# A change to a kernel

A Trainium2 kernel in raw Bass. Each change is traced through the code before it is run; then its result is given, and at the end why.

## The inputs

From the reference program:

~~~python
D_MODEL = 1024
BATCH = 1
SEQ = 1024
DEPTH = 1
D_PLE = 256
GLA_HEADS = 4
GLA_DK = 64
GLA_DV = 128
GLA_KEY = GLA_HEADS * GLA_DK
GLA_VAL = GLA_HEADS * GLA_DV
GLA_GATE_RANK = 16
GLA_GATE_NORM = 16.0
GLA_CHUNK = 64
POOL_WINDOWS = (2, 4, 8, 16)
POOL_GROUPS = len(POOL_WINDOWS)
POOL_WIDTH = D_MODEL - GLA_VAL
POOL_GC = POOL_WIDTH // POOL_GROUPS
D_MIX = GLA_VAL + POOL_WIDTH
D_IN = 2 * GLA_KEY + 2 * GLA_VAL + GLA_GATE_RANK + POOL_WIDTH
D_FF = ((8 * D_MODEL + 3 * 256 - 1) // (3 * 256)) * 256
EPS = 1e-6
kernel_name = "hybrid_gla_multiscale_pool_block"
_drawn_inputs = setup_inputs
def setup_inputs(seed: int = 0) -> dict:
    key = jax.random.key(seed)
    ks = jax.random.split(key, 20)
    f32 = jnp.float32
    def nrm(k, shape, fan_in):
        return jax.random.normal(k, shape, f32) * (fan_in ** -0.5)
    def gain(k, shape):
        return 1.0 + 0.02 * jax.random.normal(k, shape, f32)
    return {
        "x": jax.random.normal(ks[0], (BATCH, SEQ, D_MODEL), f32),
        "p": jax.random.normal(ks[1], (DEPTH, BATCH, SEQ, D_PLE), f32),
        "ln_mix": gain(ks[2], (DEPTH, D_MODEL)),
        "w_in": nrm(ks[3], (DEPTH, D_MODEL, D_IN), D_MODEL),
        "w_gate_lr": nrm(ks[4], (DEPTH, GLA_GATE_RANK, GLA_KEY), GLA_GATE_RANK),
        "b_gate": 0.1 * jax.random.normal(ks[5], (DEPTH, GLA_KEY), f32),
        "gla_norm": gain(ks[6], (DEPTH, GLA_DV)),
        "w_pool": nrm(ks[7], (DEPTH, POOL_GROUPS, POOL_GC, POOL_GC), POOL_GC),
        "pool_scale": gain(ks[8], (DEPTH, POOL_WIDTH)),
        "w_out": nrm(ks[9], (DEPTH, D_MIX, D_MODEL), D_MIX),
        "ln_ffn": gain(ks[10], (DEPTH, D_MODEL)),
        "w_ffn_gate": nrm(ks[11], (DEPTH, D_MODEL, D_FF), D_MODEL),
        "w_ffn_up": nrm(ks[12], (DEPTH, D_MODEL, D_FF), D_MODEL),
        "w_ffn_down": nrm(ks[13], (DEPTH, D_FF, D_MODEL), D_FF),
        "ln_ple": gain(ks[14], (DEPTH, D_MODEL)),
        "w_ple_gate": nrm(ks[15], (DEPTH, D_MODEL, D_MODEL), D_MODEL),
        "w_ple_proj": nrm(ks[16], (DEPTH, D_PLE, D_MODEL), D_PLE),
        "ln_final": gain(ks[17], (D_MODEL,)),
    }
def setup_inputs(seed=0):
    import zlib
    import numpy as np
    out = dict(_drawn_inputs(seed))
    spreads = {}
    factors = {'ln_mix': 3.132,
     'b_gate': 3.434,
     'gla_norm': 66.372,
     'pool_scale': 59.291,
     'ln_ffn': 13.971,
     'ln_ple': 200.0,
     'ln_final': 23.755,
     'w_ple_gate': 24.136,
     'p': 8.0,
     'w_ple_proj': 8.0}
    for name, (base, spread) in spreads.items():
        noise = np.random.default_rng([zlib.crc32(name.encode()), seed]).standard_normal(out[name].shape)
        drawn = base * np.exp(spread * noise) if base else spread * noise
        out[name] = __import__('jax').numpy.asarray(drawn.astype(out[name].dtype))
    for name, factor in factors.items():
        out[name] = (out[name] * factor).astype(out[name].dtype)
    return out
~~~

## The kernel

This version passes the check below. Parts that the changes do not touch are left out, as marked.

~~~python
from contextlib import ExitStack
import concourse.bass as bass
from concourse import mybir
F32 = mybir.dt.float32
F32R = mybir.dt.float32r
U32 = mybir.dt.uint32
ALU = mybir.AluOpType
ACT = mybir.ActivationFunctionType
P = 128
T = 1024
D = 1024
KT = D // P
TC = 512
# ... lines 14 to 16 left out
HEADS, DK, DV = 4, 64, 128
KEY, VAL = HEADS * DK, HEADS * DV
KP = KEY // P
# ... lines 20 to 22 left out
BW = 256
BT = BW // P
WINDOWS = (2, 4, 8, 16)
NG = len(WINDOWS)
HK = KT // 2
# ... lines 28 to 30 left out
LEVELS = (64, 32, 16, 8, 4, 2, 1)
NEAR = len(LEVELS) - 1
GROUPS = FF // BW
KB = 1024
# ... lines 35 to 39 left out
NB = len(BLOCKS_IN)
# ... lines 41 to 76 left out
def hybrid_block(nc, x_t, p_t, gains_in, w_in, w_gate_lr, b_gate, w_pool, w_out, w_ffn_gate, w_ffn_up,
                 w_ffn_down, w_ple_gate, w_ple_proj, consts, out):
    ctx = ExitStack()
    with ctx:
        A0 = 2 * KB
        B0, H0, W0, S0 = A0 + 64 * KB, A0 + 128 * KB, A0 + 160 * KB, A0 + 208 * KB
        def at(name, shape, offset, dt=F32):
            return nc.alloc_sbuf_tensor_at(name, shape, dt, offset=offset)
        a_hi = at("a_hi", [P, KT, T], A0, F32R)
        a_lo = at("a_lo", [P, KT, T], A0 + 32 * KB, F32R)
        mix_hi = at("mix_hi", [P, KT, T], A0, F32R)
        mix_lo = at("mix_lo", [P, KT, T], A0 + 32 * KB, F32R)
        def operand(name, offset):
            return at(name + "_hi", [P, HK, TC], offset, F32R), at(name + "_lo", [P, HK, TC], offset + 8 * KB, F32R)
        t2_hi, t2_lo = operand("t2", A0)
        t3_hi, t3_lo = operand("t3", A0 + 16 * KB)
        t4_hi, t4_lo = operand("t4", A0 + 32 * KB)
        f12 = at("f12", [P, HK, TC], A0 + 16 * KB)
# ... lines 95 to 102 stand in the diff
        end_lo = at("end_lo", [P, BT, T], A0 + 32 * KB, F32R)
        ple_t = at("ple_t", [P, 2, TC], A0 + 48 * KB)
        g_raw = [at(f"g_raw{s}", [P, KT * BW], A0 + o * KB) for s, o in enumerate((0, 40))]
        g_hi = [at(f"g_hi{s}", [P, KT * BW], A0 + o * KB, F32R) for s, o in enumerate((8, 24))]
        g_lo = [at(f"g_lo{s}", [P, KT * BW], A0 + o * KB, F32R) for s, o in enumerate((16, 32))]
        z = at("z", [P, 16, T], B0)
        pre = at("pre", [P, NCH, KEY], B0 + 48 * KB)
        soft = at("soft", [P, NCH, KEY], B0 + 56 * KB)
# ... lines 111 to 133 left out
        slot_at = [W0, W0 + 24 * KB]
        w_raw = [at(f"w_raw{s}", [P, KT * BW], o) for s, o in enumerate(slot_at)]
        w_hi = [at(f"w_hi{s}", [P, KT * BW], o + 8 * KB, F32R) for s, o in enumerate(slot_at)]
        w_lo = [at(f"w_lo{s}", [P, KT * BW], o + 16 * KB, F32R) for s, o in enumerate(slot_at)]
        ring_at = [W0 + (34 + 4 * s if s < 3 else 4 * s - 12) * KB for s in range(RING)]
        r_hi = [at(f"r_hi{s}", [P, EW], o, F32R) for s, o in enumerate(ring_at)]
        r_lo = [at(f"r_lo{s}", [P, EW], o + 2 * KB, F32R) for s, o in enumerate(ring_at)]
        raw_a = at("raw_a", [P, HK, BW], W0 + 24 * KB)
        raw_b = at("raw_b", [P, HK, BW], W0 + 28 * KB)
        raw_d = at("raw_d", [P, BT, D // 2], W0 + 12 * KB)
        s1_sum = at("s1_sum", [P, HK, P], W0 + 32 * KB)
# ... lines 145 to 150 stand in the diff
        p_lo = at("p_lo", [P, PLE // P, T], W0 + 16 * KB, F32R)
        pp_raw = at("pp_raw", [P, 2 * BW], W0 + 12 * KB)
        pp_hi = at("pp_hi", [P, 2 * BW], W0 + 14 * KB, F32R)
        pp_lo = at("pp_lo", [P, 2 * BW], W0 + 32 * KB, F32R)
        small = [S0]
        def sm(name, shape, dt=F32):
            t = at(name, shape, small[0], dt)
            n = 4
            for d in shape[1:]:
# ... lines 160 to 165 stand in the diff
        gains_all = sm("gains_all", [P, 4 * KT + NG + 1])
        gains = gains_all[:, 0:4 * KT].rearrange("p (n k) -> p n k", k=KT)
        g_pool, g_gla = gains_all[:, 4 * KT:4 * KT + NG], gains_all[:, 4 * KT + NG:4 * KT + NG + 1]
        stat = sm("stat", [P, 4, KT])
        head_ones = sm("head_ones", [P, 2])
        o_stat = sm("o_stat", [P, 3, NCH * HEADS])
        squares_at = small[0]
        squares = at("squares", [P, 2, TC], squares_at)
# ... lines 174 to 178 left out
        assert small[0] <= squares_at + 4 * KB
        small[0] = squares_at + 4 * KB
        o_sq = at("o_sq", [P, 2, TC], small[0])
        sums = sm("sums", [P, T])
        gate_c = at("gate_c", [P, BT, T], squares_at)
        assert small[0] <= nc.sbuf_usable_end, small[0]
        pb = [ctx.enter_context(nc.psum_tensor(f"pb{i}", [P, TC], F32)) for i in range(8)]
        def sem(name):
            return ctx.enter_context(nc.semaphore(name))
        class Ring:
            def __init__(self, name, first):
                self.filled, self.drained, self.first = sem(name + "_filled"), sem(name + "_drained"), first
            def bank(self, n):
                return pb[self.first + n % 4]
# ... lines 193 to 197 left out
        U_OUT = u_in(NB)
        U_PLE = U_OUT + 16
        F_NORM1, F_NORM2 = 0, F_MIX_END
        F_DOWN = F_NORM2 + 3
        F_NORM3 = F_DOWN + 16 * GROUPS
        F_NORM4 = F_NORM3 + NORM_FILLS
        proj, aux = Ring("proj", 0), Ring("aux", 4)
        BANK_X, BANK_W, BANK_Y, BANK_V = (proj.bank(U_OUT + 12 + j) for j in range(4))
        SWAPPED = (BANK_X, BANK_V), (BANK_V, BANK_X)
        OPEN_X, OPEN_W, OPEN_V = (BANK_X, BANK_V), (BANK_W, aux.bank(F_NORM2 + 3)), BANK_Y
        w_landed = [sem(f"w_landed{s}") for s in range(2)]
# ... lines 209 to 214 stand in the diff
        gate_scaled, up_scaled = sem("gate_scaled"), sem("up_scaled")
        g_landed = [sem(f"g_landed{s}") for s in range(2)]
        g_hi_ready = [sem(f"g_hi_ready{s}") for s in range(2)]
        g_lo_ready = [sem(f"g_lo_ready{s}") for s in range(2)]
        pp_landed, pp_hi_ready, pp_lo_ready = sem("pp_landed"), sem("pp_hi_ready"), sem("pp_lo_ready")
        x_landed = [sem(f"x_landed{n}") for n in range(16)]
        small_landed, ident_landed, gate_w_landed, mixer_landed, p_landed = (
            sem("small_landed"), sem("ident_landed"), sem("gate_w_landed"), sem("mixer_landed"), sem("p_landed"))
        x_back, out_stored = [sem(f"x_back{k}") for k in range(KT)], sem("out_stored")
        ones_ready, gl_zero = sem("ones_ready"), sem("gl_zero")
        key_landed, key_hi, key_lo = [sem(f"key_landed{p}") for p in range(4)], sem("key_hi"), sem("key_lo")
        query_lo = sem("query_lo")
        lr_zero, lr_landed, lr_ready = sem("lr_zero"), sem("lr_landed"), sem("lr_ready")
        x_hi_done, x_lo_done, x_sq, x_sum = sem("x_hi_done"), sem("x_lo_done"), sem("x_sq"), sem("x_sum")
        root_ready, recip_ready, diag_ready = sem("root_ready"), sem("recip_ready"), sem("diag_ready")
        soft_ready, log_ready, last_ready = sem("soft_ready"), sem("log_ready"), sem("last_ready")
        diff_ready, exp_ready, scaled_ready, exp_b_ready, q_ready = (
            sem("diff_ready"), sem("exp_ready"), sem("scaled_ready"), sem("exp_b_ready"), sem("q_ready"))
        qk_ready, diag_part, near_ready, near_part = (
            sem("qk_ready"), sem("diag_part"), sem("near_ready"), sem("near_part"))
        kv_step, silu_ready = sem("kv_step"), sem("silu_ready")
        window_step, window_ready, pooled_ready = sem("window_step"), sem("window_ready"), sem("pooled_ready")
        y_hi, y_lo = sem("y_hi"), sem("y_lo")
        o_squared, o_var, o_root, o_recip, o_scaled, o_hi, o_lo = (
            sem("o_squared"), sem("o_var"), sem("o_root"), sem("o_recip"), sem("o_scaled"), sem("o_hi"), sem("o_lo"))
        f_hi_done, f_lo_done, f_sq, f_sum = sem("f_hi_done"), sem("f_lo_done"), sem("f_sq"), sem("f_sum")
        gate_silu, gu_ready, gu_hi_ready, gu_lo_ready = (
            sem("gate_silu"), sem("gu_ready"), sem("gu_hi_ready"), sem("gu_lo_ready"))
        e_hi_done, e_lo_done, e_sq, e_sum = sem("e_hi_done"), sem("e_lo_done"), sem("e_sq"), sem("e_sum")
        p_hi_done, p_lo_done, ple_sig, h_final, y_sq, y_sum, h_gained, y_first, y_second = (
            sem("p_hi_done"), sem("p_lo_done"), sem("ple_sig"), sem("h_final"), sem("y_sq"), sem("y_sum"), sem("h_gained"),
            sem("y_first"), sem("y_second"))
# ... lines 247 to 256 left out
        def both(c):
            return slice(c * TC, (c + 1) * TC)
        def slot_of(b):
            return b % 2, (b - 2) // 2
        KEY_PIECE = KT * BW // 4
        def key_piece(p):
            return slice(p * KEY_PIECE, (p + 1) * KEY_PIECE)
        def first_entry(mat):
            return D_FIRST + 18 * (mat // 2 - 1) + 9 * (mat % 2)
        OPENING = [(0, 0), (0, 1), (0, 2), (0, 3), (1, 0), (1, 1), (1, 2), (1, 3),
                   (0, 4), (0, 5), (0, 6), (1, 4), (1, 5), (1, 6)]
        OPEN_AT = {key: e for e, key in enumerate(OPENING)}
        D_FIRST = 14
        END = D_FIRST + 18 * (GROUPS - 1)
        N_PROD = 7 * 2 * GROUPS
        N_C = 4 * 2 * GROUPS
        a11, a21 = raw_a[:, :, 0:P], raw_a[:, :, P:2 * P]
# ... lines 274 to 282 stand in the diff
            return raw_d[:, :, (j % 2) * BW:(j % 2 + 1) * BW]
        def down_weights(e):
            return r_hi[e % RING][:].rearrange("p (k n) -> p k n", k=BT), r_lo[e % RING][:].rearrange("p (k n) -> p k n", k=BT)
        def f_place(m, c):
            hi, lo = {(0, 0): (b11_hi, b11_lo), (0, 1): (t1_hi, t1_lo), (1, 0): (b21_hi, b21_lo),
                      (1, 1): (b22_hi, b22_lo)}[m // HK, c]
            return hi[:, m % HK, :], lo[:, m % HK, :]
        @block.sync
        def _(sp):
            def load(s, n, dst, src):
                if not (isinstance(n, int) and n == 0):
                    sp.wait_ge(w_lo_ready[s], n)
                sp.dma_start(dst, src).then_inc(w_landed[s], 16)
            def block_load(b):
                s, n = slot_of(b)
                if b == 3:
                    sp.wait_ge(key_lo, 4)
# ... lines 300 to 304 left out
            sp.dma_start(gains_all[:], gains_in).then_inc(small_landed, 16)
            for n in range(16):
                k, c = n % KT, n // KT
                sp.dma_start(h[:, k, both(c)], x_t[k][:, both(c)]).then_inc(x_landed[n], 16)
# ... lines 309 to 312 left out
                if n == 7:
                    sp.dma_start(lr_raw[:], w_in[:, BLOCK_AT[0]:BLOCK_AT[1]].rearrange("p (k n) -> p k n", k=KT)
                                 ).then_inc(lr_landed, 16)
                    sp.dma_start(ident[:], consts[:, 0:P]).then_inc(ident_landed, 16)
            block_load(2)
            sp.dma_start(tri[:], consts[:, P:2 * P]).then_inc(gate_w_landed, 16)
            sp.wait_ge(gl_zero, 1)
            for g in range(4):
                sp.dma_start(w_gl[32 * g:32 * g + RANK, :], w_gate_lr[0]).then_inc(gate_w_landed, 16)
            sp.dma_start(bias[:], b_gate.broadcast_to([P, KEY])).then_inc(gate_w_landed, 16)
            sp.wait_ge(x_sum, 14)
# ... lines 324 to 326 left out
            sp.dma_start(inv_t[:], consts[:, 2 * P + nm:]).then_inc(mixer_landed, 16)
            sp.dma_start(w_pl[:], w_pool[0].rearrange("g c d -> c g d")).then_inc(mixer_landed, 16)
            for b in range(3, NB + 2):
                block_load(b)
            def residual(k):
                sp.dma_start(h[:, k, :], x_t[k]).then_inc(x_back[k], 16)
            sp.wait_ge(aux.filled, FILL["o", 7] + 1)
            for k in range(KT // 2):
                residual(k)
            sp.wait_ge(o_scaled, 8)
            sp.wait_ge(aux.filled, F_MIX_END)
# ... lines 338 to 341 left out
            def matrix_half(w, i, half, dst, landed, free):
                sp.wait_ge(*free)
                sp.dma_start(dst[:], w[i][:, half * HK * BW:(half + 1) * HK * BW].rearrange("p (k n) -> p k n", k=HK)
                             ).then_inc(landed, 16)
            def down_half(i, half, free):
                sp.wait_ge(*free)
                sp.dma_start(raw_d[:], w_ffn_down[i].rearrange("p (k n) -> p k n", k=BT)[:, :, half * (D // 2):(half + 1) * (D // 2)]
# ... lines 349 to 357 stand in the diff
                down_half(i - 1, 0, (ent_lo, first_entry(2 * i)) if i > 1 else (proj.filled, U_OUT + 16))
                matrix_half(w_ffn_up, i, 0, raw_a, a_landed, (ent_lo, first_entry(2 * i) + 7))
                matrix_half(w_ffn_up, i, 1, raw_b, b_landed, (ent_lo, first_entry(2 * i) + 6))
                down_half(i - 1, 1, (ent_lo, first_entry(2 * i) + 9))
            down_half(GROUPS - 1, 0, (ent_lo, END))
            down_half(GROUPS - 1, 1, (ent_lo, END + 2))
            def gate_load(b):
                sp.dma_start(g_raw[b % 2][:], w_ple_gate[b]).then_inc(g_landed[b % 2], 16)
            def proj_load(b):
                sp.dma_start(pp_raw[:], w_ple_proj[b]).then_inc(pp_landed, 16)
            sp.wait_ge(prod_done, N_PROD)
            gate_load(0)
            gate_load(1)
            sp.wait_ge(ent_lo, END + 4)
            sp.dma_start(p_raw[:], p_t.rearrange("k p t -> p k t")).then_inc(p_landed, 16)
            proj_load(0)
            for b in range(1, 4):
                if b < 3:
                    sp.wait_ge(g_lo_ready[(b + 1) % 2], 1)
                    gate_load(b + 1)
                sp.wait_ge(pp_lo_ready, b)
                proj_load(b)
            for c, normed in enumerate((y_first, y_second)):
                for k in range(KT):
                    sp.wait_ge(normed, k + 1)
                    sp.dma_start(out[k][:, both(c)], h[:, k, both(c)]).then_inc(out_stored, 16)
            sp.wait_ge(out_stored, 16 * NC * KT)
        @block.gpsimd
        def _(pool):
            def lo_half(s, n, size):
                pool.wait_ge(w_hi_ready[s], n + 1)
                nc.gpsimd.tensor_tensor(w_lo[s][:, 0:size], w_raw[s][:, 0:size], w_hi[s][:, 0:size].bitcast(F32),
                                        ALU.subtract).then_inc(w_lo_ready[s], 1)
# ... lines 391 to 401 left out
            def windowed(g):
# ... lines 403 to 406 left out
                for d in range(g + 1):
                    sh, dst = 1 << d, window[:, d % 2, :]
                    if d:
                        joined()
                    nc.gpsimd.tensor_tensor(dst[:, sh:T], src[:, sh:T], src[:, 0:T - sh], ALU.add).then_inc(window_step, 1)
                    nc.gpsimd.tensor_copy(dst[:, 0:sh], src[:, 0:sh]).then_inc(window_step, 1)
# ... lines 413 to 436 left out
            for c in range(NC):
                pool.wait_ge(y_hi, c + 1)
                nc.gpsimd.tensor_tensor(mix_lo[:, HEADS:KT, both(c)], z[:, Z_U:Z_U + NG, both(c)],
                                        mix_hi[:, HEADS:KT, both(c)].bitcast(F32), ALU.subtract).then_inc(y_lo, 1)
            for b in range(NB + 1, NB + 4):
                block_lo(b)
            def entry_lo(first, q, src):
                pool.wait_ge(ent_hi, first + (q + 1))
                kts = src.shape[1]
                nc.gpsimd.tensor_tensor(r_lo[q % RING][:].rearrange("p (k n) -> p k n", k=kts), src,
                                        r_hi[q % RING][:].bitcast(F32).rearrange("p (k n) -> p k n", k=kts), ALU.subtract
                                        ).then_inc(ent_lo, 1)
            def matrix_lo(first, q, sums4, halves16, source=SOURCE, end=7):
                def lo(idx):
                    entry_lo(first, q + idx, source[idx])
                p11, _, p12, _, _, p22, p21 = source
                lo(0)
                pool.wait_ge(b_landed, halves16 + 16)
                nc.gpsimd.tensor_tensor(s1_at, p21, p22, ALU.add).then_inc(sum_done, 1)
                lo(1)
                lo(2)
                nc.gpsimd.tensor_tensor(p21, p11, p21, ALU.subtract).then_inc(sum_done, 1)
                pool.wait_ge(sum_done, sums4 + 2)
                nc.gpsimd.tensor_tensor(p11, s1_at, p11, ALU.subtract).then_inc(sum_done, 1)
                pool.wait_ge(sum_done, sums4 + 3)
# ... lines 462 to 477 stand in the diff
                entry_lo(0, END + j, down_piece(j))
            def gate_lo(b):
                pool.wait_ge(g_hi_ready[b % 2], b // 2 + 1)
                nc.gpsimd.tensor_tensor(g_lo[b % 2][:], g_raw[b % 2][:], g_hi[b % 2][:].bitcast(F32), ALU.subtract
                                        ).then_inc(g_lo_ready[b % 2], 1)
            def proj_lo(b):
                pool.wait_ge(pp_hi_ready, b + 1)
                nc.gpsimd.tensor_tensor(pp_lo[:], pp_raw[:], pp_hi[:].bitcast(F32), ALU.subtract).then_inc(pp_lo_ready, 1)
# ... lines 486 to 488 left out
            for k in range(PLE // P):
                pool.wait_ge(p_hi_done, k + 1)
                nc.gpsimd.tensor_tensor(p_lo[:, k, :], p_raw[:, k, :], p_hi[:, k, :].bitcast(F32), ALU.subtract
                                        ).then_inc(p_lo_done, 1)
            for n in range(16):
# ... lines 494 to 497 left out
                else:
                    pool.wait_ge(e_sum, n)
                    nc.gpsimd.tensor_tensor(total, total, sq, ALU.add).then_inc(e_sum, 1)
# ... lines 501 to 509 left out
        def _(act):
# ... lines 511 to 541 left out
            def square_x(n):
# ... lines 543 to 545 left out
                dst = squares[:, n % 2, :] if m else sums[:, both(c)]
                nc.scalar.activation(dst, h[:, m, both(c)], ACT.Square).then_inc(x_sq, 1)
# ... lines 548 to 623 left out
            mix_hi_o(0)
            silu_unit(8, 3)
            mix_hi_y(1)
            block_hi(NB + 1)
            mix_hi_o(1)
            def entry_hi(q, src, *waits):
                for w in waits:
# ... lines 631 to 640 stand in the diff
                act.wait_ge(prod_done, prods7 + (idx + 1))
                if idx == 0:
                    act.wait_ge(c_done, c4)
                if idx == 5:
                    act.wait_ge(c_done, c4 + 1)
                x, v = SWAPPED[up]
                dst, bank = {0: (c_s1, x), 1: (c_s5, BANK_W), 4: (c_s2, x), 5: (c_s1, v)}[idx]
                nc.scalar.copy(dst[:], bank[:]).then_inc(copy_done, 1)
            def gate_act(g2, k):
                act.wait_ge(gate_scaled, g2 + (k + 1))
                nc.scalar.activation(gate_c[:, k, :], gate_c[:, k, :], ACT.Silu).then_inc(gate_silu, 1)
            def gu_high(g2, k, hi):
                act.wait_ge(gu_ready, g2 + (k + 1))
# ... lines 654 to 660 stand in the diff
                    act.wait_ge(*w)
                nc.scalar.copy(dst[:], bank[:]).then_inc(copy_done, 1)
            def sum_high(hi, raw, k, nth):
                act.wait_ge(t_sum, 3 * k + nth)
                nc.scalar.copy(hi[:, k, :], raw[:, k, :]).then_inc(t_hi, 1)
            for n in range(16):
                if n in (4, 8):
                    block_hi(NB + 1 + n // 4)
                act.wait_ge(proj.drained, U_OUT + n + 1)
                m, c = out_tile(n)
                hi, lo = f_place(m, c)
                if (m // HK, c) == (0, 1):
                    act.wait_ge(t1_diff, m + 1)
                    src = t1_raw[:, m, :]
                else:
                    src = h[:, m, both(c)]
# ... lines 677 to 714 stand in the diff
                    opening_copy(p, c_s1, OPEN_V, (c_done, 2))
# ... lines 716 to 722 stand in the diff
                def released(q):
                    if q < 0:
                        return [(prod_done, d * 14 + 14), (aux.filled, d * 16 + F_DOWN)]
                    if q < 7:
                        return [(prod_done, d * 14 + (14 + q + 1))]
                    if q < 9:
                        return [(aux.filled, d * 16 + (F_DOWN + 4 * (q - 6)))]
                    if q < 16:
                        return [(prod_done, d * 14 + (21 + q - 8))]
# ... lines 732 to 746 stand in the diff
                    step_hi(k + 5)
                    if k == 0:
                        for tile in range(BT):
                            gu_high(d * 2, tile, gu_hi)
                    if k < 7:
                        product_copy(k, d * 14 + 14, d * 8 + 8, 0)
                    elif k < 9:
# ... lines 754 to 804 left out
        def _(dve):
# ... lines 806 to 842 left out
            def add_x(n):
# ... lines 844 to 847 left out
                V.tensor_tensor(sums[:, both(c)], sums[:, both(c)], squares[:, n % 2, :], ALU.add).then_inc(x_sum, 1)
            def query_low(p):
                dve.wait_ge(w_hi_ready[0], 1)
                V.tensor_tensor(w_lo[0][:, key_piece(p)], w_raw[0][:, key_piece(p)], w_hi[0][:, key_piece(p)].bitcast(F32),
                                ALU.subtract).then_inc(query_lo if p < 3 else w_lo_ready[0], 1)
# ... lines 853 to 910 left out
            def level_diff(lev):
                s = LEVELS[lev]
                left, right = halves(flat_b, s)
                ref = flat_b.rearrange("p (n s) -> p n s", s=2 * s)[:, :, s - 1:s].broadcast_to([P, KP * T // (2 * s), s])
                o_left, o_right = halves(scaled[:, lev % 2, :], s)
                V.tensor_tensor(o_left, ref, left, ALU.subtract).then_inc(diff_ready, 1)
                V.tensor_tensor(o_right, right, ref, ALU.subtract).then_inc(diff_ready, 1)
# ... lines 918 to 927 left out
            def near_product():
                dve.wait_ge(scaled_ready, 2 * (NEAR + 1))
                left, right = halves(scaled[:, NEAR % 2, :], LEVELS[NEAR])
                V.tensor_tensor(left, left, right, ALU.mult).then_inc(near_ready, 1)
# ... lines 932 to 940 left out
            def drain(kind, n):
# ... lines 942 to 978 left out
                elif kind == "kv":
                    for t in range(2 * n, min(2 * n + 2, NCH - 1)):
                        part = bank[:, (t % 2) * 2 * DV:(t % 2 + 1) * 2 * DV].rearrange("p (a v) -> p a v", a=KP)
                        closing = t == min(2 * n + 1, NCH - 2)
                        if t == 0:
                            V.tensor_copy(state[:, 1, :, :], part).then_inc(kv_step, 1)
# ... lines 985 to 1003 left out
                else:
                    s, r, c = LEVELS[kind], n % 2, n // 2
                    dst = attn[:, r, 4 * c:4 * c + 4, :, :].rearrange("p t a (n s) -> p (t a) n s", s=2 * s)
                    dst = dst[:, :, :, s:2 * s]
# ... lines 1008 to 1018 left out
            def pooled(g):
                w = WINDOWS[g]
                dve.wait_ge(window_ready, g + 1)
                V.scalar_tensor_tensor(out=z[:, Z_U + g, w:T], in0=window[:, g % 2, w:T], scalar=1.0 / w,
                                       in1=z[:, Z_U + g, w:T], op0=ALU.mult, op1=ALU.subtract).then_inc(pooled_ready, 1)
                V.tensor_tensor(z[:, Z_U + g, 0:w], head_t[:, 0:w], z[:, Z_U + g, 0:w], ALU.subtract
                                ).then_inc(pooled_ready, 1)
            def o_var_of(c):
                dve.wait_ge(o_squared, 4 * c + 4)
                V.tensor_scalar(o_stat[:, 1, 16 * c:16 * c + 16], o_stat[:, 0, 16 * c:16 * c + 16], 1.0 / DV, EPS,
                                ALU.mult, ALU.add).then_inc(o_var, 1)
# ... lines 1030 to 1037 left out
            def o_low(n):
                c, hd = n // HEADS, n % HEADS
                dve.wait_ge(o_hi, n + 1)
                V.tensor_tensor(mix_lo[:, hd, both(c)], gated[:, hd, both(c)], mix_hi[:, hd, both(c)].bitcast(F32),
                                ALU.subtract).then_inc(o_lo, 1)
            dve.wait_ge(mixer_landed, 16 * 3)
            for j in range(4):
# ... lines 1045 to 1047 left out
                if j == 1:
                    dve.wait_ge(soft_ready, 3)
                    V.scalar_tensor_tensor(out=soft[:], in0=pre[:], scalar=0.0, in1=soft[:], op0=ALU.min,
                                           op1=ALU.subtract).then_inc(log_ready, 1)
# ... lines 1052 to 1103 left out
            for n in range(16):
                m, c = out_tile(n)
                dve.wait_ge(x_back[m], 16)
                dve.wait_ge(proj.filled, U_OUT + n + 1)
                V.tensor_tensor(h[:, m, both(c)], h[:, m, both(c)], proj.bank(U_OUT + n)[:], ALU.add
                                ).then_inc(proj.drained, 1)
                if (m // HK, c) == (0, 1):
                    dve.wait_ge(proj.drained, U_OUT + n + 1)
# ... lines 1112 to 1119 left out
            def sum_tiles(k):
                dve.wait_ge(f12_ready, k + 1)
                sum_tile(t3_raw[:, k, :], h[:, HK + k, both(1)], HK + k, f12[:, k, :], ALU.subtract)
                dve.wait_ge(t_sum, 3 * k + 1)
                sum_tile(t2_raw[:, k, :], h[:, k, both(0)], k, t3_raw[:, k, :], ALU.add)
                dve.wait_ge(t_sum, 3 * k + 2)
                sum_tile(t4_raw[:, k, :], h[:, HK + k, both(0)], HK + k, t2_raw[:, k, :], ALU.subtract)
# ... lines 1127 to 1130 left out
            def c_tile(dst, idx, prods7, c4, k, up=0):
                x = SWAPPED[up][0]
                bank, copied, need = {0: (BANK_Y, c_s1, 1), 1: (BANK_W, c_s2, 3), 2: (x, c_s5, 3), 3: (x, c_s1, 4)}[k]
                dve.wait_ge(prod_done, prods7 + idx)
                dve.wait_ge(copy_done, c4 + need)
                V.tensor_tensor(dst, copied[:], bank[:], ALU.add).then_inc(c_done, 1)
            def opening_tile(dst, mat, idx, copies, copied, bank):
                dve.wait_ge(prod_done, OPEN_AT[mat, idx] + 1)
                dve.wait_ge(copy_done, copies)
                V.tensor_tensor(dst, copied[:], bank[:], ALU.add).then_inc(c_done, 1)
            def gate_scale(g2, row):
                V.tensor_tensor(gate_c[:, row, :], gate_c[:, row, :], rms_all[:], ALU.mult).then_inc(gate_scaled, 1)
            def up_scale(g2, row, part=up_c):
                V.tensor_tensor(part[:], part[:], rms_all[:], ALU.mult).then_inc(up_scaled, 1)
            def up_gate(g2, row, part=up_c):
                dve.wait_ge(up_scaled, g2 + (row + 1))
                dve.wait_ge(gate_silu, g2 + (row + 1))
                V.tensor_tensor(gate_c[:, row, :], gate_c[:, row, :], part[:], ALU.mult).then_inc(gu_ready, 1)
            def gate_row(g2, prods7, c4, row):
# ... lines 1150 to 1152 left out
                else:
                    c_tile(gate_c[:, 1, both(1)], 7, prods7, c4, 2)
                    c_tile(gate_c[:, 1, both(0)], 7, prods7, c4, 3)
                dve.wait_ge(c_done, c4 + (2 * row + 2))
                gate_scale(g2, row)
            def up_row(g2, prods7, c4, row):
                if row == 0:
                    c_tile(up_c[:, both(0)], 3, prods7, c4, 0, 1)
                    c_tile(up_c[:, both(1)], 5, prods7, c4, 1, 1)
                else:
                    dve.wait_ge(gu_ready, g2 + 1)
                    c_tile(up_c[:, both(1)], 7, prods7, c4, 2, 1)
                    c_tile(up_c[:, both(0)], 7, prods7, c4, 3, 1)
                dve.wait_ge(c_done, c4 + (2 * row + 2))
                up_scale(g2, row)
            def gu_low(g2, k, hi, lo):
                dve.wait_ge(gu_hi_ready, g2 + (k + 1))
                V.tensor_tensor(lo[:, k, :], gate_c[:, k, :], hi[:, k, :].bitcast(F32), ALU.subtract).then_inc(gu_lo_ready, 1)
            def ffn_add(d, n, m, c):
# ... lines 1172 to 1188 stand in the diff
            V.reciprocal(stat[:, 3, :], stat[:, 1, :]).then_inc(recip_ready, 2)
            dve.wait_ge(recip_ready, 4)
# ... lines 1191 to 1200 stand in the diff
            for row in range(2):
                gate_scale(0, row)
            opening_tile(up_c[:, both(1)], 1, 4, 7, c_s2, OPEN_W[1])
            opening_tile(up_c0[:, both(1)], 1, 6, 7, c_s50, OPEN_X[1])
            opening_tile(up_c0[:, both(0)], 1, 6, 8, c_s1, OPEN_X[1])
            dve.wait_ge(c_done, 8)
            for row, part in enumerate((up_c, up_c0)):
                up_scale(0, row, part)
            for row, part in enumerate((up_c, up_c0)):
                up_gate(0, row, part)
# ... lines 1211 to 1243 left out
            for pair in range(8):
# ... lines 1245 to 1259 left out
                for n in ns:
# ... lines 1261 to 1267 left out
                    V.tensor_tensor(h[:, m, both(c)], h[:, m, both(c)], ple_t[:, n % 2, :], ALU.add).then_inc(h_final, 1)
# ... lines 1269 to 1279 left out
        def _(pe):
# ... lines 1281 to 1302 left out
            def token_sums(f0, c, ready):
                f = f0 + 2 * c
                pe.wait_ge(*ready)
# ... lines 1306 to 1389 left out
            def level_fills(lev):
# ... lines 1391 to 1394 left out
                for j in range(4 * KP):
                    for c in range(NC):
                        t, a = 4 * c + j // KP, j % KP
                        for r in range(2):
                            rows = slice(r * DK, (r + 1) * DK)
                            right = sc[rows, a, t, :].rearrange("p (n s) -> p n s", s=2 * s)[:, :, s:2 * s]
# ... lines 1401 to 1422 left out
            def query_ready(k):
                pe.wait_ge(*((query_lo, k // 2 + 1) if k < 6 else (w_lo_ready[0], 1)))
# ... lines 1425 to 1450 left out
            for b in range(2, NB):
                s, n = slot_of(b)
                if b > 2:
                    pe.wait_ge(w_lo_ready[s], n + 1)
                for j in range(4):
# ... lines 1456 to 1459 left out
                    else:
                        m, c = in_tile(b, j)
                        unit(u, w_hi[s], w_lo[s], 2, m, a_hi, a_lo, c,
                             ready=query_ready if (b, j) == (2, 0) else None)
# ... lines 1464 to 1466 left out
            for b in range(4):
                s, n = slot_of(NB + b)
                pe.wait_ge(w_lo_ready[s], n + 1)
# ... lines 1470 to 1476 left out
            def product(idx, q, lo_wait, waits, bank, x_h, x_l, start, ready=None):
                pe.wait_ge(ent_lo, lo_wait)
                for w in waits:
                    pe.wait_ge(*w)
                wh, wl = weights(q)
                for k in range(HK):
                    if ready is not None:
                        pe.wait_ge(*ready(k))
# ... lines 1485 to 1487 left out
                i.then_inc(prod_done, 1)
# ... lines 1489 to 1497 left out
            def opening_matrices():
                hazards = {(0, 0): [(proj.drained, U_OUT + 13)], (0, 1): [(proj.drained, U_OUT + 14)],
                           (0, 2): [(proj.drained, U_OUT + 15)], (0, 3): [(copy_done, 2)],
                           (1, 0): [(proj.drained, U_OUT + 16)], (1, 1): [(aux.drained, F_NORM2)], (1, 2): [(c_done, 1)],
# ... lines 1502 to 1530 left out
            def down_half(d, half):
                for j in (2 * half, 2 * half + 1):
                    q = D_FIRST + 7 + 7 * half + j
                    pe.wait_ge(ent_lo, d * 18 + (q + 1))
# ... lines 1535 to 1544 left out
            for n in range(16):
                m, c = n % KT, n // KT
                if c == 0 and m % 2 == 0:
                    pe.wait_ge(ent_lo, END + m // 2 + 1)
                down_unit(GROUPS - 1, END + m // 2, n, m, c, end_hi, end_lo)
            pe.wait_ge(c_done, N_C)
            for pair in range(8):
# ... lines 1552 to 1554 left out
                for n in ns:
# ... lines 1556 to 1558 left out
                    unit(u, g_hi[s], g_lo[s], BT, m % 2, e_hi, e_lo, c,
                         ready=(lambda k: pe.wait_ge(e_lo_done, KT * n + k + 1)) if n < 2 else None)
# ... lines 1561 to 1638 left out
~~~

## The check

Each version is built for the chip and then run in the instruction-level simulator with its race detector on. The run must end, and the outputs must be finite and agree with the reference within bounds. A version can fail by a data race, a semaphore race, a deadlock, NaN or inf, wrong values, a read of memory that it has not written, or a refusal by the build. The simulator fills memory that was never written with NaN and refuses most reads of bytes that still belong to an earlier tile.

## Change 1, to the kernel above

~~~diff
--- before.py
+++ after.py
@@ -95,8 +95,8 @@
         t2_raw, t3_raw, t4_raw = (at(f"t{j}_raw", [P, HK, TC], A0 + o * KB) for j, o in ((2, 8), (3, 24), (4, 40)))
         gu_hi = at("gu_hi", [P, BT, T], A0 + 48 * KB, F32R)
         gu_lo = at("gu_lo", [P, BT, T], A0 + 56 * KB, F32R)
-        raw_a0 = at("raw_a0", [P, HK, BW], A0 + 48 * KB)
-        raw_b0 = at("raw_b0", [P, HK, BW], A0 + 52 * KB)
+        c_s51 = at("c_s51", [P, TC], A0 + 48 * KB)
+        up12 = at("up12", [P, HK, P], A0 + 50 * KB)
         c_s50 = at("c_s50", [P, TC], A0 + 56 * KB)
         up_c0 = at("up_c0", [P, T], A0 + 60 * KB)
         end_hi = at("end_hi", [P, BT, T], A0 + 24 * KB, F32R)
@@ -145,6 +145,7 @@
         c_s1 = at("c_s1", [P, TC], W0 + 16 * KB)
         c_s2 = at("c_s2", [P, TC], W0 + 18 * KB)
         c_s5 = at("c_s5", [P, TC], W0 + 46 * KB)
+        up11 = at("up11", [P, HK, P], W0 + 46 * KB)
         up_c = at("up_c", [P, T], W0 + 20 * KB)
         p_raw = at("p_raw", [P, PLE // P, T], W0 + 24 * KB)
         p_hi = at("p_hi", [P, PLE // P, T], W0 + 34 * KB, F32R)
@@ -160,6 +161,7 @@
                 n *= d
             small[0] += (n + 31) // 32 * 32
             return t
+        up21, up22 = (at(n, [P, HK, P], small[0] + o * KB) for n, o in (("up21", 0), ("up22", 2)))
         rms_all = sm("rms_all", [P, T])
         ident = sm("ident", [P, P])
         ones = sm("ones", [P, P])
@@ -209,6 +211,7 @@
         w_hi_ready = [sem(f"w_hi_ready{s}") for s in range(2)]
         w_lo_ready = [sem(f"w_lo_ready{s}") for s in range(2)]
         a_landed, b_landed, d_landed = sem("a_landed"), sem("b_landed"), sem("d_landed")
+        up11_landed, up12_landed, up2_landed = sem("up11_landed"), sem("up12_landed"), sem("up2_landed")
         ent_hi, ent_lo, sum_done = sem("ent_hi"), sem("ent_lo"), sem("sum_done")
         prod_done, copy_done, c_done = sem("prod_done"), sem("copy_done"), sem("c_done")
         t1_diff, f12_ready, t_sum, t_hi, t_lo = sem("t1_diff"), sem("f12_ready"), sem("t_sum"), sem("t_hi"), sem("t_lo")
@@ -274,9 +277,7 @@
         a12, a22 = raw_b[:, :, 0:P], raw_b[:, :, P:2 * P]
         s1_at = s1_sum[:]
         SOURCE = [a11, s1_at, a12, a12, a11, a22, a21]
-        o11, o21 = raw_a0[:, :, 0:P], raw_a0[:, :, P:2 * P]
-        o12, o22 = raw_b0[:, :, 0:P], raw_b0[:, :, P:2 * P]
-        OPEN_SOURCE = [SOURCE, [o11, s1_at, o12, o12, o11, o22, o21]]
+        OPEN_SOURCE = [SOURCE, [up11[:], s1_at, up12[:], up12[:], up11[:], up22[:], up21[:]]]
         def weights(e):
             return r_hi[e % RING][:].rearrange("p (k n) -> p k n", k=HK), r_lo[e % RING][:].rearrange("p (k n) -> p k n", k=HK)
         def down_piece(j):
@@ -349,9 +350,16 @@
                              ).then_inc(d_landed, 16)
             matrix_half(w_ffn_gate, 0, 0, raw_a, a_landed, (w_lo_ready[1], 5))
             matrix_half(w_ffn_gate, 0, 1, raw_b, b_landed, (w_lo_ready[1], 5))
-            sp.wait_ge(ent_lo, 3)
-            matrix_half(w_ffn_up, 0, 0, raw_a0, a_landed, (proj.filled, U_OUT + 16))
-            matrix_half(w_ffn_up, 0, 1, raw_b0, b_landed, (proj.filled, U_OUT + 16))
+            def up_quarter(dst, half, right, landed):
+                part = w_ffn_up[0][:, half * HK * BW:(half + 1) * HK * BW].rearrange("p (k n) -> p k n", k=HK)
+                sp.dma_start(dst[:], part[:, :, right * P:(right + 1) * P]).then_inc(landed, 16)
+            sp.wait_ge(proj.drained, U_OUT)
+            up_quarter(up21, 0, 1, up2_landed)
+            up_quarter(up22, 1, 1, up2_landed)
+            sp.wait_ge(proj.filled, U_OUT + 12)
+            up_quarter(up11, 0, 0, up11_landed)
+            sp.wait_ge(proj.filled, U_OUT + 16)
+            up_quarter(up12, 1, 0, up12_landed)
             for i in range(1, GROUPS):
                 matrix_half(w_ffn_gate, i, 0, raw_a, a_landed, (ent_lo, first_entry(2 * i - 1) + 7 if i > 1 else OPEN_AT[0, 6] + 1))
                 matrix_half(w_ffn_gate, i, 1, raw_b, b_landed, (ent_lo, first_entry(2 * i - 1) + 6 if i > 1 else OPEN_AT[0, 5] + 1))
@@ -462,16 +470,37 @@
                 nc.gpsimd.tensor_tensor(p12, p12, p11, ALU.subtract).then_inc(sum_done, 1)
                 for idx in range(3, end):
                     lo(idx)
-            for mat in range(2):
-                matrix_lo(0, OPEN_AT[mat, 0], 4 * mat, 16 * mat, OPEN_SOURCE[mat], end=4)
-            for e in range(8, D_FIRST):
-                mat, idx = OPENING[e]
-                entry_lo(0, e, OPEN_SOURCE[mat][idx])
+            def opening_lo(*entries):
+                for e in entries:
+                    mat, idx = OPENING[e]
+                    entry_lo(0, e, OPEN_SOURCE[mat][idx])
+            def opening_sum(mat, nth):
+                p11, _, p12, _, _, p22, p21 = OPEN_SOURCE[mat]
+                out, a, b, op = [(s1_at, p21, p22, ALU.add), (p21, p11, p21, ALU.subtract), (p11, s1_at, p11, ALU.subtract),
+                                 (p12, p12, p11, ALU.subtract)][nth]
+                if nth > 1:
+                    pool.wait_ge(sum_done, 4 * mat + nth)
+                nc.gpsimd.tensor_tensor(out, a, b, op).then_inc(sum_done, 1)
+            opening_lo(0)
+            pool.wait_ge(b_landed, 16)
+            opening_sum(0, 0)
+            opening_sum(0, 1)
+            opening_lo(1, 2)
+            opening_sum(0, 2)
+            opening_sum(0, 3)
+            opening_lo(3, 4)
+            pool.wait_ge(up2_landed, 32)
+            opening_sum(1, 0)
+            opening_sum(1, 1)
+            opening_sum(1, 2)
+            opening_lo(5, 6)
+            opening_sum(1, 3)
+            opening_lo(*range(7, D_FIRST))
             with pool.Fori(0, GROUPS - 1) as d:
-                matrix_lo(d * 18, D_FIRST, d * 8 + 8, d * 32 + 32)
+                matrix_lo(d * 18, D_FIRST, d * 8 + 8, d * 32 + 16)
                 for j in range(2):
                     entry_lo(d * 18, D_FIRST + 7 + j, down_piece(j))
-                matrix_lo(d * 18, D_FIRST + 9, d * 8 + 12, d * 32 + 48)
+                matrix_lo(d * 18, D_FIRST + 9, d * 8 + 12, d * 32 + 32)
                 for j in range(2):
                     entry_lo(d * 18, D_FIRST + 16 + j, down_piece(j))
             for j in range(4):
@@ -631,10 +660,10 @@
                     act.wait_ge(*w)
                 kts = src.shape[1]
                 nc.scalar.copy(r_hi[q % RING][:].rearrange("p (k n) -> p k n", k=kts), src).then_inc(ent_hi, 1)
-            def matrix_hi(q, idx, sums4, halves16, *waits, source=SOURCE):
+            def matrix_hi(q, idx, sums4, halves16, *waits):
                 ready = [(a_landed, halves16 + 16), (sum_done, sums4 + 1), (b_landed, halves16 + 16), (sum_done, sums4 + 4),
                          (sum_done, sums4 + 3), (b_landed, halves16 + 16), (sum_done, sums4 + 2)][idx]
-                entry_hi(q, source[idx], ready, *waits)
+                entry_hi(q, SOURCE[idx], ready, *waits)
             def product_copy(idx, prods7, c4, up):
                 if idx not in (0, 1, 4, 5):
                     return
@@ -654,7 +683,11 @@
                 nc.scalar.copy(hi[:, k, :], gate_c[:, k, :]).then_inc(gu_hi_ready, 1)
             def opening_hi(e, *waits):
                 mat, idx = OPENING[e]
-                matrix_hi(e, idx, 4 * mat, 16 * mat, *waits, source=OPEN_SOURCE[mat])
+                first, third, sixth = (((a_landed, 16), (b_landed, 16), (b_landed, 16)),
+                                       ((up11_landed, 16), (up12_landed, 16), (up2_landed, 32)))[mat]
+                ready = [first, (sum_done, 4 * mat + 1), third, (sum_done, 4 * mat + 4), (sum_done, 4 * mat + 3), sixth,
+                         (sum_done, 4 * mat + 2)][idx]
+                entry_hi(e, OPEN_SOURCE[mat][idx], ready, *waits)
             def opening_copy(p, dst, bank, *waits):
                 act.wait_ge(prod_done, p + 1)
                 for w in waits:
@@ -677,38 +710,39 @@
                 nc.scalar.activation(hi, src, ACT.Copy, scale=gains[:, 1, m:m + 1]).then_inc(f_hi_done, 1)
                 square(n, m, c, f_sq, f_sum)
                 if n in (12, 13, 14):
-                    opening_hi(n - 12, (proj.filled, U_OUT + 12))
+                    for e in ((0, 1), (2,), (3, 4))[n - 12]:
+                        opening_hi(e, (proj.filled, U_OUT + 12) if e < 3 else (w_lo_ready[0], 6))
             act.wait_ge(proj.filled, U_OUT + 16)
             for k in range(HK):
                 nc.scalar.activation(f12[:, k, :], h[:, k, both(1)], ACT.Copy, scale=gains[:, 1, k:k + 1]
                                      ).then_inc(f12_ready, 1)
-            opening_hi(3, (w_lo_ready[0], 6))
+            opening_hi(5)
             opening_copy(0, c_s1, OPEN_X[0])
-            opening_hi(4)
+            opening_hi(6, (prod_done, 1))
             opening_copy(1, c_s5, OPEN_W[0])
+            opening_hi(7, (prod_done, 2))
             sum_high(t2_hi, t2_raw, 0, 2)
-            opening_hi(5)
-            opening_hi(6, (prod_done, 1))
+            opening_hi(8, (prod_done, 3))
             sum_high(t2_hi, t2_raw, 1, 2)
+            opening_hi(9, (prod_done, 4))
             sum_high(t2_hi, t2_raw, 2, 2)
+            sum_high(t2_hi, t2_raw, 3, 2)
             opening_copy(4, c_s1, OPEN_X[1], (c_done, 1))
-            sum_high(t2_hi, t2_raw, 3, 2)
-            opening_copy(5, c_s50, OPEN_W[1])
-            opening_hi(7, (prod_done, 2))
-            opening_hi(8, (prod_done, 3))
             for k in range(HK):
                 sum_high(t4_hi, t4_raw, k, 3)
-            opening_hi(9, (prod_done, 4))
+            opening_copy(5, c_s50, OPEN_W[1])
             act.wait_ge(aux.drained, F_NORM2 + 1)
             nc.scalar.activation(stat[:, 1, :], stat[:, 0, :], ACT.Sqrt).then_inc(root_ready, 2)
             for k in range(HK):
                 sum_high(t3_hi, t3_raw, k, 1)
             for p in range(5, 14):
                 e = p + 5
+                if p == 12:
+                    opening_copy(p, c_s1, OPEN_V, (c_done, 5))
                 if e < D_FIRST:
                     opening_hi(e, (prod_done, e - 5))
                 else:
-                    matrix_hi(e, e - D_FIRST, 8, 32, (prod_done, e - 5))
+                    matrix_hi(e, e - D_FIRST, 8, 16, (prod_done, e - 5))
                 if p == 8:
                     opening_copy(p, c_s2, OPEN_X[0])
                 if p == 9:
@@ -716,7 +750,6 @@
                 if p == 11:
                     opening_copy(p, c_s2, OPEN_X[1], (c_done, 3))
                 if p == 12:
-                    opening_copy(p, c_s1, OPEN_V, (c_done, 5))
                     for tile in range(BT):
                         gate_act(0, tile)
             def ffn_steps(d, last=False):
@@ -732,15 +765,15 @@
                     return [(aux.filled, d * 16 + (F_DOWN + 4 * (q - 13)))]
                 def step_hi(q):
                     if q < 7:
-                        matrix_hi(D_FIRST + q, q, d * 8 + 8, d * 32 + 32, *released(q - 6))
+                        matrix_hi(D_FIRST + q, q, d * 8 + 8, d * 32 + 16, *released(q - 6))
                     elif q < 9:
                         entry_hi(D_FIRST + q, down_piece(q - 7), (d_landed, d * 32 + 16), *released(q - 6))
                     elif q < 16:
-                        matrix_hi(D_FIRST + q, q - 9, d * 8 + 12, d * 32 + 48, *released(q - 6))
+                        matrix_hi(D_FIRST + q, q - 9, d * 8 + 12, d * 32 + 32, *released(q - 6))
                     elif q < 18:
                         entry_hi(D_FIRST + q, down_piece(q - 16), (d_landed, d * 32 + 32), *released(q - 6))
                     elif not last:
-                        matrix_hi(D_FIRST + q, q - 18, d * 8 + 16, d * 32 + 64, *released(q - 6))
+                        matrix_hi(D_FIRST + q, q - 18, d * 8 + 16, d * 32 + 48, *released(q - 6))
                     elif q < 22:
                         entry_hi(D_FIRST + q, down_piece(q - 18), (d_landed, d * 32 + (48 if q < 20 else 64)), *released(q - 6))
                 for k in range(18):
@@ -1172,17 +1205,18 @@
                 dve.wait_ge(aux.filled, d * 16 + (F_DOWN + n + 1))
                 V.tensor_tensor(h[:, m, both(c)], h[:, m, both(c)], aux.bank(F_DOWN + n)[:], ALU.add
                                 ).then_inc(aux.drained, 1)
-            for k in range(3):
-                sum_tiles(k)
+            sum_tiles(0)
+            sum_tiles(1)
             opening_tile(gate_c[:, 0, both(0)], 0, 2, 1, c_s1, BANK_Y)
+            sum_tiles(2)
             sum_tiles(3)
             for k in range(HK):
                 sum_low(k, t2_raw, t2_hi, t2_lo, k)
             dve.wait_ge(aux.filled, F_NORM2 + 1)
             V.tensor_scalar(stat[:, 0, :], aux.bank(F_NORM2)[:, 0:KT], 1.0 / D, EPS, ALU.mult, ALU.add).then_inc(aux.drained, 1)
-            opening_tile(up_c[:, both(0)], 1, 2, 3, c_s1, BANK_Y)
             for k in range(HK):
                 sum_low(HK + k, t4_raw, t4_hi, t4_lo, k)
+            opening_tile(up_c[:, both(0)], 1, 2, 3, c_s1, BANK_Y)
             for k in range(HK):
                 sum_low(2 * HK + k, t3_raw, t3_hi, t3_lo, k)
             dve.wait_ge(root_ready, 4)
@@ -1191,10 +1225,11 @@
             V.tensor_tensor(sums[:].rearrange("p (t c) -> p t c", c=P), ident[:].unsqueeze(1).broadcast_to([P, KT, P]),
                             stat[:, 3, :].unsqueeze(2).broadcast_to([P, KT, P]), ALU.mult).then_inc(diag_ready, 2)
             opening_tile(gate_c[:, 0, both(1)], 0, 4, 5, c_s2, OPEN_W[0])
+            dve.wait_ge(ent_lo, D_FIRST)
             for c in range(NC):
                 dve.wait_ge(aux.filled, F_NORM2 + 2 + c)
                 V.tensor_copy(rms_all[:, both(c)], aux.bank(F_NORM2 + 1 + c)[:]).then_inc(aux.drained, 1)
-            opening_tile(gate_c[:, 1, both(1)], 0, 6, 5, c_s5, OPEN_X[0])
+            opening_tile(gate_c[:, 1, both(1)], 0, 6, 5, c_s51, OPEN_X[0])
             opening_tile(gate_c[:, 1, both(0)], 0, 6, 6, c_s1, OPEN_X[0])
             dve.wait_ge(aux.drained, F_DOWN)
             dve.wait_ge(c_done, 5)
~~~

### Trace

1. The hunks, in order.
   - Allocation at A0: `raw_a0` and `raw_b0` go. `c_s51` (2 KiB at A0+48 KB) and `up12` (2 KiB at A0+50 KB) come in.
   - Allocation at W0: `up11` is placed at W0+46 KB, the offset of `c_s5`.
   - Small area: `up21`/`up22` are placed on the first 4 KiB, where `rms_all` also lies.
   - Semaphores `up11_landed`, `up12_landed`, `up2_landed` are added.
   - `OPEN_SOURCE[1]` points at the new tiles.
   - The sync queue loads matrix 1 of the opening in four quarters instead of two halves.
   - GPSIMD: `opening_lo`/`opening_sum` replace `matrix_lo` for the opening. Loop constants drop by 16.
   - ScalarE: `opening_hi` gets its own ready table, and entries and copies are reordered.
   - VectorE: tiles are moved, a wait on `ent_lo` is added, and one `opening_tile` reads `c_s51` instead of `c_s5`.

2. Landing counts. `a_landed` and `b_landed` now get 16 from gate matrix 0, then 16 per later half. For d=0 the first matrix is gate 1, value 32; `matrix_hi(..., d * 32 + 16)` waits for 16+16=32. The second (up 1) waits for 32+16=48. With d=1 the first waits for 48+16=64, the fourth increment after the opening's. The loop tail for the next d uses `d * 32 + 48`, giving 64 at d=0. `matrix_lo` uses the same numbers, and the preview `matrix_hi(e, e - D_FIRST, 8, 16, ...)` waits for 32. These agree.

3. Sum order on GPSIMD, matrix 0. Sum 0 writes `s1_at`, sum 1 rewrites a21, then `opening_lo(1, 2)` reads s1 and raw a12. Sum 2 rewrites a11 after `sum_done` 2, and sum 3 rewrites a12 after `sum_done` 3. Raw a11 was last needed by entry 0 and sum 1; raw a12 by entry 2, whose low half precedes sum 3. Entry 10 reads a21 after `sum_done` 2. This closes.

4. Sum order, matrix 1. `opening_lo(3, 4)` waits for `ent_hi` 5. Sums (1,0), (1,1), (1,2) run with `up2_landed` 32 and `sum_done` 6 before the third. Entry 5 reads `s1_at` after `sum_done` 5, entry 6 reads raw `up12`, and only then does sum (1,3) subtract `up11` from `up12`, after `sum_done` 7. Entry 3 on ScalarE waited for `sum_done` 4, and entry 4's high half follows it, so reuse of `s1_at` comes after all of matrix 0's sums. Within GPSIMD this closes.

5. New load destinations. `up11` covers W0+46 to W0+48 KB, the end of `w_lo[1]` (W0+40 to 48 KB). Its load waits for `proj.filled` U_OUT+12; slot 1's last block appears to end there, since `raw_a` takes `w_raw[1]` after `w_lo_ready[1]` 5 and the ring slots 0 to 2 also use U_OUT+12. `up12` lies in `mix_lo` bytes and waits for U_OUT+16, after all `w_out` units. `up21`/`up22` share `rms_all`; the earlier readers of `rms_all` are left out, and VectorE's rewrite waits for `ent_lo` D_FIRST=14, after entries 12 and 13 have been read.

6. Does the wait on `ent_lo` 14 deadlock? Entry 13's high half is issued at p=8 with `prod_done` 8, before `opening_copy(8, c_s2, ...)`. VectorE's preceding tile needs that copy, so entry 13 has already been issued on ScalarE. GPSIMD finishes it without VectorE. No cycle appears in the printed lines; part of the PE hazard table is left out.

7. Who writes `c_s51`? The read is `opening_tile(gate_c[:, 1, both(1)], 0, 6, 5, c_s51, OPEN_X[0])`. The opening copies after the change are: 0 to `c_s1`, 1 to `c_s5`, 4 to `c_s1`, 5 to `c_s50`, 8 to `c_s2`, 9 to `c_s1`, 11 to `c_s2`, 12 to `c_s1`. The line `opening_copy(1, c_s5, OPEN_W[0])` is unchanged context. No printed line writes `c_s51`. Its bytes last held `mix_lo[:, 4, :]`, so product 1's contribution to this quarter of the gate is replaced by stale low halves. That alone would spoil values on a chip; the simulator refuses most reads of bytes that still belong to an earlier tile.

8. What does copy 1 overwrite? `c_s5` and `up11` are both 2 KiB at W0+46 KB: [P, 512] and [P, 4, 128] fp32, exactly the same bytes. After copy 1, `up11` is still needed: entry 11, (1,4), reads it at p=6, and sums (1,1), (1,2), (1,3) touch it.

9. Is copy 1 ordered against those sums? ScalarE runs `opening_hi(5)`, copy 0, `opening_hi(6, (prod_done, 1))`, copy 1, then `opening_hi(7)`. Its largest acquired `sum_done` before copy 1 is 5, from entry 5: only sum (1,0). Entry 6 adds `up12_landed` 16 and `prod_done` 1. Copy 1 adds `prod_done` 2, whose products need entries 0 and 1; the PE hazards printed for (0,1) name only `proj.drained`. Sum (1,1) reads `up11`, (1,2) reads and writes it, and (1,3) reads it, all raising `sum_done` to 6, 7 and 8. The first ScalarE wait for any of those is entry 7's `sum_done` 8, after copy 1.

10. Could the reverse path order them? GPSIMD reaches sum (1,3) after `opening_lo(5, 6)`, which waits for `ent_hi` 7. That increment comes from entry 6's high half, issued before copy 1, so it carries nothing about copy 1. Sums (1,1) and (1,2) wait only for `up2_landed` and `sum_done`. The Trainium skill's overview states that engines run in parallel and synchronize only through semaphores, and calls unsynced concurrent access to one memory a hazard. Hence a ScalarE write and GPSIMD read/write of W0+46 KB are unordered in both directions.

11. Remaining places. Copy 12 moves ahead of `matrix_hi` at p=12 and waits for `c_done` 5, supplied by VectorE's earlier tiles. VectorE's move of `opening_tile(up_c..., 1, 2, 3, c_s1, ...)` past the t4 low halves needs copy 4, the third copy, issued before ScalarE's t4 high halves. Copy 4 waits for `c_done` 1, the tile now after `sum_tiles(1)`. `sum_high(t2_hi, t2_raw, 3, 2)` needs `t_sum` 11 from `sum_tiles(3)`, behind that same tile, which needs only copy 0. These close.

12. Weighing. The unordered pair of step 9 exists on every schedule and comes before VectorE reads the unwritten `c_s51`. Clobbered `up11` and stale `c_s51` would also be faults (refused reads in the simulator, wrong values on a chip), but only later. The forecast is a data race on the bytes shared by `c_s5` and `up11`, between copy 1 on ScalarE and the matrix 1 sums on GPSIMD.

Verdict before the run: it fails with a data race (chance of passing: 3 in 100).

### Result

The version failed with a data race.

~~~text
RaceCondition: Single-core race (core 0)
WRITE(c_s5_132) without proper synchronization with prior op WRITE(up11_133) which is Pool instruction #61, but this WRITE is only synchronized with Pool instructions through #59.
Prior Instruction I-517 :  PL TensorTensor wait:S[sum_done]>=6 out=[dt.float32@up11_133_set:[[512, 128], [1, 512]]] in=[dt.float32@s1_sum_129_set:[[512, 128], [1, 512]], dt.float32@up11_133_set:[[512, 128], [1, 512]]] op=AluOpType.subtract  update:S[sum_done]++1
Current Instruction I-1050 : ACT TensorCopy wait:S[prod_done]>=2 out=[dt.float32@c_s5_132_set:[[512, 128], [1, 512]]] in=[dt.float32@pb3_set:[[512, 128], [1, 512]]]  update:S[copy_done]++1
~~~

## Trying a fix

Steps 7 to 10 already found the fault: Pool instruction #61 is sum (1,2), which writes `up11` at `sum_done` 6, and copy 1 on ScalarE, waiting for `prod_done` 2, writes the same bytes as `c_s5` while synchronized only through #59. The copy must go to `c_s51`, the tile that its reader names.

~~~diff
--- before.py
+++ after.py
@@ -720,5 +720,5 @@
             opening_copy(0, c_s1, OPEN_X[0])
             opening_hi(6, (prod_done, 1))
-            opening_copy(1, c_s5, OPEN_W[0])
+            opening_copy(1, c_s51, OPEN_W[0])
             opening_hi(7, (prod_done, 2))
             sum_high(t2_hi, t2_raw, 0, 2)
~~~

Copy 1 now fills the tile that VectorE reads at copy count 2, and nothing in the opening writes over `up11` except its own sum. The bytes at A0+48 KB are free of `mix_lo` readers, because ScalarE has waited for `proj.filled` U_OUT+16, and `gu_hi` comes after `gu_ready`. No count changes. What remains is the left-out readers of `rms_all` and the left-out PE hazards, which could hide a second fault; a pass is likely. Chance of passing: 88 in 100.

The patched version passed the check.

The passing run confirms that moving copy 1 to `c_s51` removes the fault; the patched version was not run on a chip. The patch adds no wait and takes back no part of the change. The forecast has VectorE reading "at copy count 2": copy 1 is the second copy, but the `opening_tile` that reads `c_s51` waits for `copy_done` 5. The forecast's remaining risks rested on left-out lines.

## Why change 1 failed

The rule that decides the case is in the Trainium skill's overview: engines synchronize only through semaphores. In the passing kernel copy 1 was harmless, because matrix 1 of the opening lay in `raw_a0` and `raw_b0`, away from `c_s5`. A chip would be harmed (not run): either order damages a value, since entry 11 needs `up11` later and a tile reads `c_s51`, which no printed line writes.

The trace in hindsight. Steps 8 to 10 decided it, and they hold.

Two steps contain false words. Step 2: "the fourth increment after the opening's"; 64 is the fourth counting the opening's 16, so the third after it. Step 11: "which needs only copy 0"; that tile also waits for `prod_done` 3, from `OPEN_AT[0, 2] + 1`.

Step 7's second fault, `c_s51` without a writer, is absent from the patched version, where copy 1 writes it. Step 5 rested on left-out lines for earlier readers of `rms_all`, and step 6 on left-out PE hazards; the passing run supports both in the simulator only.

To carry over. When a change gives an existing buffer's bytes to a new tile and adds a replacement buffer, check that each write whose reader moved to the replacement buffer has moved with it, and that every write left under the old name is ordered, through a wait or an explicit drain, against the writes and reads of the new tile on the same bytes: after its last use, or before its first write.
